# A change to a kernel

A Trainium2 kernel in Tile for eight cores. Each change is traced through the code before it is run; then its result is given, and at the end why.

## The inputs

From the reference program:

~~~python
D_MODEL = 2048
BATCH = 1
SEQ = 256
DEPTH = 2
GRID_W = 64
N_MIXERS = 2
HEAD_DIM = 128
A_HEADS = 16
A_KV_HEADS = 4
ROPE_THETA = 10000.0
A_Q_BLOCK = 128
A_QKV_WIDTH = (A_HEADS + 2 * A_KV_HEADS) * HEAD_DIM
B_GROUPS = ((128, 1), (512, 4), (2048, 16))
B_HEADS_PER_GROUP = 8
B_Q_BLOCK = 64
B_WIDTH = len(B_GROUPS) * B_HEADS_PER_GROUP * HEAD_DIM
B_QKV_WIDTH = 3 * B_WIDTH
REL_BUCKETS = 32
REL_MAX_DISTANCE = 1024
D_FF = 5632
CONV_WIDTH = 3
EPS = 1e-6
NEG_INF = -1e30
N_A_LAYERS = (DEPTH + 1) // 2
N_B_LAYERS = DEPTH // 2
kernel_name = "hybrid_axial_gqa_dilated_convffn_encoder"
_drawn_inputs = setup_float32
def setup_float32(seed: int = 0) -> dict:
    key = jax.random.key(0)
    ks = jax.random.split(key, 16)
    f32 = jnp.float32
    nrm = lambda k, shape, sc: jax.random.normal(k, shape, f32) * sc
    return {
        "x": jax.random.normal(ks[0], (BATCH, SEQ, D_MODEL), f32),
        "a_w_qkv": nrm(ks[1], (N_A_LAYERS, D_MODEL, A_QKV_WIDTH), D_MODEL ** -0.5),
        "a_w_o": nrm(ks[2], (N_A_LAYERS, A_HEADS * HEAD_DIM, D_MODEL), (A_HEADS * HEAD_DIM) ** -0.5),
        "a_q_gain": 1.0 + nrm(ks[3], (N_A_LAYERS, HEAD_DIM), 0.02),
        "a_k_gain": 1.0 + nrm(ks[4], (N_A_LAYERS, HEAD_DIM), 0.02),
        "b_w_qkv": nrm(ks[5], (N_B_LAYERS, D_MODEL, B_QKV_WIDTH), D_MODEL ** -0.5),
        "b_w_o": nrm(ks[6], (N_B_LAYERS, B_WIDTH, D_MODEL), B_WIDTH ** -0.5),
        "rel_bias": nrm(ks[7], (REL_BUCKETS, len(B_GROUPS) * B_HEADS_PER_GROUP), 0.5),
        "mix_norm": 1.0 + nrm(ks[8], (DEPTH, D_MODEL), 0.02),
        "ffn_norm": 1.0 + nrm(ks[9], (DEPTH, D_MODEL), 0.02),
        "w_up": nrm(ks[10], (DEPTH, D_MODEL, 2 * D_FF), D_MODEL ** -0.5),
        "conv_w": nrm(ks[11], (DEPTH, CONV_WIDTH, 2 * D_FF), CONV_WIDTH ** -0.5),
        "conv_b": nrm(ks[12], (DEPTH, 2 * D_FF), 0.01),
        "w_down": nrm(ks[13], (DEPTH, D_FF, D_MODEL), D_FF ** -0.5),
        "final_norm": 1.0 + nrm(ks[14], (D_MODEL,), 0.02),
    }
def setup_float32(seed=0):
    import zlib
    import numpy as np
    out = dict(_drawn_inputs(seed))
    spreads = {}
    factors = {'a_q_gain': 8.0,
     'a_k_gain': 8.0,
     'mix_norm': 8.0,
     'conv_b': 5.507,
     'final_norm': 21.625,
     'ffn_norm': 4.929,
     'rel_bias': 3.565}
    for name, (base, spread) in spreads.items():
        noise = np.random.default_rng([zlib.crc32(name.encode()), seed]).standard_normal(out[name].shape)
        drawn = base * np.exp(spread * noise) if base else spread * noise
        out[name] = __import__('jax').numpy.asarray(drawn.astype(out[name].dtype))
    for name, factor in factors.items():
        out[name] = (out[name] * factor).astype(out[name].dtype)
    return out
def setup_inputs():
    return {k: jnp.asarray(v).astype(jnp.bfloat16) for k, v in setup_float32(0).items()}
~~~

## The kernel

This version passes the check below.

~~~python
import math
import ml_dtypes
import numpy as np
import concourse.bass as bass
from concourse import mybir
BF = mybir.dt.bfloat16
F32 = mybir.dt.float32
F16 = mybir.dt.float16
I32 = mybir.dt.int32
ALU = mybir.AluOpType
ACTF = mybir.ActivationFunctionType
AX = mybir.AxisListType
G8 = [list(range(8))]
ALL = ("core_a", "core_b", "hbm")
EPS = 1e-6
SCALE = 128 ** -0.5
NEG = -1e30
FF = 704
def input_shard_spec():
    return {
        "a_w_o": (None, None, ALL),
        "b_w_o": (None, None, ALL),
        "w_down": (None, ALL, None),
        "ffn_norm": (None, ALL),
        "final_norm": (ALL,),
    }
def _bf(a):
    return np.ascontiguousarray(np.asarray(a, np.float32).astype(ml_dtypes.bfloat16))
def _bucket(rel):
    nb, max_exact = 16, 8
    base = np.where(rel > 0, nb, 0)
    n = np.abs(rel)
    nf = np.maximum(n, 1).astype(np.float32)
    large = max_exact + (
        np.log(nf / np.float32(max_exact)) / np.float32(math.log(1024 / max_exact)) * np.float32(nb - max_exact)
    ).astype(np.int32)
    large = np.minimum(large, nb - 1)
    return base + np.where(n < max_exact, n, large)
def _rope_tables():
    pos = np.arange(256)
    inv = (10000.0 ** (-np.arange(32, dtype=np.float64) / 32)).astype(np.float32)
    rows = (pos // 64).astype(np.float32)[:, None] * inv[None]
    cols = (pos % 64).astype(np.float32)[:, None] * inv[None]
    t = [np.cos(rows), np.cos(cols), -np.sin(rows), -np.sin(cols), np.sin(rows), np.sin(cols)]
    return np.stack(t, axis=1).astype(np.float32)
def kernel(tc, ins, outs):
    nc = tc.nc
    out = outs[0]
    pid = nc.sync.partition_id()
    ident_np = np.eye(128)
    c_ident = nc.inline_tensor(_bf(np.stack([ident_np, ident_np[::-1]], axis=1)), name="c_ident")
    c_identf = nc.inline_tensor(ident_np.astype(np.float32), name="c_identf")
    c_rope = nc.inline_tensor(np.ascontiguousarray(_rope_tables().reshape(2, 128, 6, 32).transpose(1, 0, 2, 3)), name="c_rope")
    delta = np.arange(511) - 255
    oh = np.zeros((32, 512), np.float32)
    oh[_bucket(delta), np.arange(511)] = 1.0
    c_oh = nc.inline_tensor(_bf(oh), name="c_oh")
    mk = np.full((24, 512), NEG, np.float32)
    for g, dil in enumerate((1, 4, 16)):
        ok = (np.abs(delta) <= 64 * dil) & (delta % dil == 0)
        mk[g * 8:(g + 1) * 8, :511][:, ok] = 0.0
    c_mask = nc.inline_tensor(mk, name="c_mask")
    with tc.sbuf_pool(name="const", bufs=1) as cp, tc.sbuf_pool(name="wts", bufs=1) as wp, \
            tc.sbuf_pool(name="big", bufs=1) as bp, tc.sbuf_pool(name="work", bufs=2) as kp, \
            tc.psum_pool(name="ps", bufs=7) as pp, tc.psum_pool(name="pw", bufs=1) as pw, \
            tc.tile_pool(name="dr", bufs=1, space=bass.MemoryType.DRAM) as dp:
        def bank(shape=(128, 512), dt=F32, name="bk"):
            return pp.tile(list(shape), dt, name=name, tag="bk")
        chain = []
        def after(inst, on, why):
            tc.add_manual_dep(inst.ins, on.ins.name, mybir.DependencyInfo(mybir.DependencyClass.Sync, mybir.DependencyReason.DATA), reason=why)
        def load(out_, in_, depth=3):
            d = nc.sync.dma_start(out=out_, in_=in_)
            if len(chain) >= depth:
                after(d, chain[-depth], "pace")
            chain.append(d)
            return d
        gates = {}
        def opens(name, inst):
            for d in gates.pop(name, []):
                after(d, inst, name)
        ordered = tc.manual_schedule(engines={mybir.EngineType.PE, mybir.EngineType.DVE, mybir.EngineType.Activation, mybir.EngineType.SP})
        ordered.__enter__()
        x_sb = [bp.tile([128, 2048], BF, name=f"x_sb{t}", tag=("A", "A2")[t]) for t in range(2)]
        ident = cp.tile([128, 2, 128], BF, name="ident")
        idb = ident[:, 0, :]
        flip = ident[:, 1, :]
        grow0 = cp.tile([16, 128], BF, name="grow0")
        grow = cp.tile([8, 128], BF, name="grow")
        rope = bp.tile([128, 2, 6, 32], F32, name="rope", tag="oy0")
        gqk = cp.tile([128, 2, 128], BF, name="gqk")
        nc.sync.dma_start(out=x_sb[0][:], in_=ins["x"][0, 0:128, :])
        nc.scalar.dma_start(out=ident[:], in_=c_ident[:, :, :])
        nc.scalar.dma_start(out=grow0[:], in_=ins["mix_norm"][0, :].rearrange("(k p) -> k p", p=128))
        nc.scalar.dma_start(out=gqk[:, 0, :], in_=ins["a_q_gain"][0, :].partition_broadcast(128))
        nc.scalar.dma_start(out=gqk[:, 1, :], in_=ins["a_k_gain"][0, :].partition_broadcast(128))
        nc.scalar.dma_start(out=rope[:], in_=c_rope[:, :, :, :])
        identf = cp.tile([128, 128], F32, name="identf")
        nc.scalar.dma_start(out=identf[:], in_=c_identf[:, :])
        wqa = wp.tile([128, 16, 512], BF, name="wqa", tag="wqa")
        aq = ins["a_w_qkv"]
        kv = pid // 2
        for c in range(4):
            rows = slice(c * 512, (c + 1) * 512)
            ks = slice(c * 4, (c + 1) * 4)
            nc.sync.dma_start(out=wqa[:, ks, 0:256], in_=aq[0, rows, bass.ds(pid * 256, 256)].rearrange("(k p) c -> p k c", p=128))
            nc.sync.dma_start(out=wqa[:, ks, 256:384], in_=aq[0, rows, bass.ds(kv * 128 + 2048, 128)].rearrange("(k p) c -> p k c", p=128))
            nc.sync.dma_start(out=wqa[:, ks, 384:512], in_=aq[0, rows, bass.ds(kv * 128 + 2560, 128)].rearrange("(k p) c -> p k c", p=128))
            if c == 0:
                nc.sync.dma_start(out=x_sb[1][:], in_=ins["x"][0, 128:256, :])
        def small(out_, in_):
            nc.sync.dma_start(out=out_, in_=in_)
        xres = cp.tile([128, 2, 256], BF, name="xres")
        small(xres[:], ins["x"][0, :, bass.ds(pid * 256, 256)].rearrange("(t p) c -> p t c", p=128))
        small(grow[0:4, :], ins["ffn_norm"][:, :].rearrange("l (k p) -> (l k) p", p=128))
        small(grow[4:6, :], ins["mix_norm"][1, bass.ds(pid * 256, 256)].rearrange("(k p) -> k p", p=128))
        small(grow[6:8, :], ins["final_norm"][:].rearrange("(k p) -> k p", p=128))
        onesw = bp.tile([128, 512], BF, name="onesw", tag="warm")
        nc.vector.memset(onesw[:], 1.0)
        onesf = cp.tile([128, 128], F32, name="onesf")
        nc.vector.memset(onesf[:], 1.0)
        oneb = cp.tile([128, 1], BF, name="oneb")
        nc.vector.memset(oneb[:], 1.0)
        nhalf = cp.tile([128, 4], F32, name="nhalf")
        nc.vector.memset(nhalf[:], -0.5)
        dummy = cp.tile([128, 1], F32, name="dummy")
        wbank = pw.tile([128, 512], F32, name="wbank")
        def warm(n, cols=512):
            a = onesw[:, 0:128]
            for _ in range(n):
                nc.tensor.matmul(wbank[:, 0:cols], a, onesw[:, 0:cols], start=True, stop=True)
        def preload(func):
            nc.scalar.activation(dummy[:], nhalf[:, 0:1], func)
        idh = cp.tile([128, 128], F16, name="idh")
        nc.vector.tensor_copy(idh[:], idb)
        ssx = cp.tile([128, 2], F32, name="ssx")
        junk = bp.tile([128, 2048], BF, name="junk", tag="hx0")
        xT = [bp.tile([128, 16, 128], BF, name=f"xT{t}", tag=("B", "B2")[t]) for t in range(2)]
        wqs = wqa[:].bitcast(F16)
        gTa = cp.tile([128, 16], F32, name="gTa")
        pq = [bank(), bank()]
        def x_in(t):
            nc.scalar.activation(junk[:], x_sb[t][:], ACTF.Square, accum_out=ssx[:, t:t + 1])
            for gk in range(2):
                pt = bank([128, 8, 128], BF)
                for k in range(8):
                    kb = gk * 8 + k
                    nc.tensor.transpose(pt[:, k, :], x_sb[t][:, kb * 128:(kb + 1) * 128], idb)
                nc.vector.tensor_copy(xT[t][:, gk * 8:(gk + 1) * 8, :], pt[:])
        def qkv_mm(c, t):
            for kb in range(c * 4, c * 4 + 4):
                nc.tensor.matmul(pq[t][:], xT[t][:, kb, :], wqs[:, kb, :], start=kb == 0, stop=kb == 15)
        def fold(c):
            for kb in range(c * 4, c * 4 + 4):
                nc.vector.tensor_scalar(wqs[:, kb, :], wqa[:, kb, :], gTa[:, kb:kb + 1], None, ALU.mult)
        preload(ACTF.Exp)
        x_in(0)
        pg = bank([128, 16], BF)
        nc.tensor.transpose(pg[:], grow0[:], idb[0:16, 0:16])
        nc.vector.tensor_copy(gTa[:], pg[:])
        fold(0)
        qkv_mm(0, 0)
        x_in(1)
        qkv_mm(0, 1)
        cg = bp.tile([128, 2, 3, 128], F32, name="cg", tag="act")
        sg = bp.tile([128, 2, 3, 128], F32, name="sg", tag="qkT")
        for t in range(2):
            for hh in range(3):
                gi = gqk[:, 0 if hh < 2 else 1, :].rearrange("p (a b c) -> p a b c", a=2, b=2)
                cv_ = cg[:, t, hh, :].rearrange("p (a b c) -> p a b c", a=2, b=2)
                sv_ = sg[:, t, hh, :].rearrange("p (a b c) -> p a b c", a=2, b=2)
                for b in range(2):
                    nc.gpsimd.tensor_tensor(cv_[:, :, b, :], rope[:, t, 0:2, :], gi[:, :, b, :], ALU.mult)
                    nc.gpsimd.tensor_tensor(sv_[:, :, b, :], rope[:, t, 2 + 2 * b:4 + 2 * b, :], gi[:, :, 1 - b, :], ALU.mult)
        rstd = cp.tile([128, 2], F32, name="rstd")
        rstd2 = cp.tile([128, 2], F32, name="rstd2")
        fold(1)
        for t in range(2):
            qkv_mm(1, t)
        nc.vector.tensor_scalar(rstd[:], ssx[:], 1.0 / 2048, EPS, ALU.mult, ALU.add)
        nc.vector.reciprocal(rstd2[:], rstd[:])
        nc.vector.tensor_scalar(rstd2[:], rstd2[:], 1.0 / 128, None, ALU.mult)
        nc.gpsimd.tensor_tensor(rstd[:], rstd[:], nhalf[:, 0:2], ALU.pow)
        fold(2)
        for t in range(2):
            qkv_mm(2, t)
        stok = cp.tile([128, 2], F32, name="stok")
        sinv = cp.tile([128, 2], F32, name="sinv")
        sbc = cp.tile([128, 256], F32, name="sbc")
        nc.vector.tensor_scalar(stok[:].bitcast(I32), rstd[:].bitcast(I32), 0x7F800000, None, ALU.bitwise_and)
        nc.vector.reciprocal(sinv[:], stok[:])
        for t in range(2):
            dg0 = kp.tile([128, 128], F32, name="dg")
            nc.vector.tensor_scalar(dg0[:], identf[:], stok[:, t:t + 1], None, ALU.mult)
            pb0 = bank([128, 128], F32)
            nc.tensor.matmul(pb0[:], onesf[:], dg0[:], start=True, stop=True)
            nc.scalar.copy(sbc[:, t * 128:(t + 1) * 128], pb0[:])
        fold(3)
        for t in range(2):
            qkv_mm(3, t)
        woa = [bp.tile([128, 8, 256], BF, name=f"woa{i}", tag=("A", "A2")[i]) for i in range(2)]
        crow = cp.tile([88, 128], BF, name="crow")
        cw = ins["conv_w"].rearrange("l t n -> (l t) n")
        cb = ins["conv_b"]
        aux = bp.tile([32, 2048], BF, name="aux", tag="B")
        oh_sb = aux[:, 0:512]
        ln = aux[0:24, 512:1024]
        mask_sb = aux[0:24, 1024:2048].bitcast(F32)
        rb = cp.tile([32, 24], BF, name="rb")
        smalls = []
        for gv in range(2):
            for lt in range(6):
                smalls.append((crow[gv * 30 + lt * 5:gv * 30 + lt * 5 + 5, :], cw[lt, bass.ds(pid * FF + gv * 5632, 640)].rearrange("(c p) -> c p", p=128)))
            smalls.append((crow[60:66, gv * 64:(gv + 1) * 64], cw[:, bass.ds(pid * FF + gv * 5632 + 640, 64)]))
            for l in range(2):
                smalls.append((crow[66 + gv * 10 + l * 5:71 + gv * 10 + l * 5, :], cb[l, bass.ds(pid * FF + gv * 5632, 640)].rearrange("(c p) -> c p", p=128)))
            smalls.append((crow[86:88, gv * 64:(gv + 1) * 64], cb[:, bass.ds(pid * FF + gv * 5632 + 640, 64)]))
        smalls += [(oh_sb, c_oh[:, :]), (mask_sb, c_mask[:, :]), (rb[:], ins["rel_bias"][:, :])]
        def some_small(n):
            for _ in range(min(n, len(smalls))):
                small(*smalls.pop(0))
        def load_up(l):
            w = wp.tile([128, 16, 2 * FF], BF, name=f"wup{l}", tag="wup")
            w5 = wp.tile([128, 16, 128], BF, name=f"w5{l}", tag="w5")
            for r in range(8):
                for gv in range(2):
                    d = load(w[:, r * 2:(r + 1) * 2, gv * FF:(gv + 1) * FF],
                         ins["w_up"][l, r * 256:(r + 1) * 256, bass.ds(pid * FF + gv * 5632, FF)].rearrange("(k p) c -> p k c", p=128))
                    if l == 0 and r >= 4:
                        gates.setdefault("up0", []).append(d)
                    some_small(2)
            return w, w5
        def load_down(l):
            w = wp.tile([128, 6, 2048], BF, name=f"wdn{l}", tag="wdn")
            for c in range(5):
                for h in range(2):
                    load(w[:, c, h * 1024:(h + 1) * 1024], ins["w_down"][l, c * 128:(c + 1) * 128, h * 1024:(h + 1) * 1024])
            load(w[0:64, 5, :], ins["w_down"][l, 640:704, :])
            return w
        for i in range(2):
            for h in range(2):
                load(woa[i][:, h * 4:h * 4 + 4], ins["a_w_o"][0, i * 1024 + h * 512:i * 1024 + h * 512 + 512].rearrange("(k p) c -> p k c", p=128))
                some_small(2)
        wup0 = load_up(0)
        some_small(99)
        qT = bp.tile([128, 3, 256], F32, name="qTa", tag="qTa")
        va = cp.tile([128, 2, 128], F16, name="va")
        cs = cp.tile([128, 2, 3], F32, name="cs")
        scq = cp.tile([128, 2, 2], F32, name="scq")
        nscq = cp.tile([128, 2, 2], F32, name="nscq")
        rq = [kp.tile([128, 3, 128], F32, name="t1", tag="wa") for _ in range(2)]
        rt = [kp.tile([128, 3, 128], F32, name="t2", tag="wb") for _ in range(2)]
        ptq = [bank([128, 3, 128], F32) for _ in range(2)]
        def head_ssq(t):
            for hh in (2, 0, 1):
                nc.scalar.activation(junk[:, hh * 128:(hh + 1) * 128], pq[t][:, hh * 128:(hh + 1) * 128], ACTF.Square, accum_out=cs[:, t, hh:hh + 1])
        def rope_mul(t, h0, h1):
            n = h1 - h0
            qk = pq[t][:, h0 * 128:h1 * 128]
            nc.vector.tensor_tensor(rq[t][:, h0:h1], qk.rearrange("p (h d) -> p h d", h=n), cg[:, t, h0:h1], ALU.mult)
            t2v = rt[t][:, h0:h1].rearrange("p h (a b c) -> p (h a) b c", a=2, b=2)
            qv = qk.rearrange("p (x b c) -> p x b c", x=2 * n, b=2)
            sgv = sg[:, t, h0:h1].rearrange("p h (a b c) -> p (h a) b c", a=2, b=2)
            for b in range(2):
                nc.vector.tensor_tensor(t2v[:, :, b, :], qv[:, :, 1 - b, :], sgv[:, :, b, :], ALU.mult)
        def rope_add(t, h0, h1):
            nc.vector.tensor_tensor(rq[t][:, h0:h1], rq[t][:, h0:h1], rt[t][:, h0:h1], ALU.add)
        def head_rstd(t):
            nc.vector.tensor_scalar(cs[:, t], cs[:, t], rstd2[:, t:t + 1], EPS, ALU.mult, ALU.add)
            nc.gpsimd.tensor_tensor(cs[:, t], cs[:, t], nhalf[:, 0:3], ALU.pow)
        def k_out(t):
            kk = kp.tile([128, 128], F32, name="kk", tag="dg")
            nc.vector.tensor_scalar(kk[:], rq[t][:, 2, :], cs[:, t, 2:3], rstd[:, t:t + 1], ALU.mult, ALU.mult)
            nc.tensor.transpose(ptq[t][:, 2, :], kk[:], identf[:])
            nc.scalar.copy(qT[:, 2, t * 128:(t + 1) * 128], ptq[t][:, 2])
        def q_out(t):
            for hh in range(2):
                nc.tensor.transpose(ptq[t][:, hh, :], rq[t][:, hh, :], identf[:])
            nc.scalar.copy(qT[:, 0:2, t * 128:(t + 1) * 128], ptq[t][:, 0:2])
        hres = cp.tile([128, 2, 256], F32, name="hres")
        gT = cp.tile([128, 8], F32, name="gT")
        head_ssq(0)
        rope_mul(0, 0, 3)
        head_rstd(0)
        rope_add(0, 0, 3)
        head_ssq(1)
        rope_mul(1, 2, 3)
        head_rstd(1)
        rope_add(1, 2, 3)
        prx = [bank([128, 2, 128], BF) for _ in range(2)]
        for t in range(2):
            for j in range(2):
                nc.tensor.transpose(prx[t][:, j, :], xres[:, t, j * 128:(j + 1) * 128], idb)
        pg = bank([128, 8], BF)
        nc.tensor.transpose(pg[:], grow[:], idb[0:8, 0:8])
        warm(2)
        q_out(0)
        warm(4)
        k_out(0)
        k_out(1)
        for t in range(2):
            nc.scalar.copy(hres[:, :, t * 128:(t + 1) * 128], prx[t][:])
            nc.scalar.activation(va[:, t, :], pq[t][:, 384:512], ACTF.Copy, scale=rstd[:, t:t + 1])
        rope_mul(1, 0, 2)
        rope_add(1, 0, 2)
        for t in range(2):
            nc.vector.tensor_scalar(scq[:, t], cs[:, t, 0:2], rstd[:, t:t + 1], SCALE, ALU.mult, ALU.mult)
        nc.vector.tensor_scalar(nscq[:], scq[:], -1.0, None, ALU.mult)
        def allgather(dst, src, stream):
            with tc.collective(replica_groups=G8, shared_outs=[dst], sems=1, stream=stream) as cc:
                (recv,) = cc.sems
                inc = cc.remote_dma_broadcast_einops(dst, src, remote_sem=recv, repeat="R p f -> S p R f")
                cc.wait_inc(recv, inc, acquire=[dst])
        def alltoall(dst, src, stream):
            with tc.collective(replica_groups=G8, shared_outs=[dst], sems=1, stream=stream) as cc:
                (recv,) = cc.sems
                inc = cc.remote_dma_broadcast_einops(dst, src, remote_sem=recv, rearrange="R p (S f) -> S p R f")
                cc.wait_inc(recv, inc, acquire=[dst])
        psc = [[bank([128, 256], F32) for _ in range(2)] for _ in range(2)]
        pA = [kp.tile([128, 2, 256], F16, name="pA", tag="wa") for _ in range(2)]
        mxA = cp.tile([128, 2, 2], F32, name="mxA")
        lsA = cp.tile([128, 2, 2], F32, name="lsA")
        pTA = [kp.tile([128, 2, 2, 128], F16, name="pT", tag="wb") for _ in range(2)]
        def a_max(t, hh):
            m = mxA[:, t, hh:hh + 1]
            nc.vector.tensor_reduce(m, psc[t][hh][:], AX.X, ALU.max)
            nc.vector.tensor_tensor(m, m, nscq[:, t, hh:hh + 1], ALU.mult)
            nc.scalar.activation(pA[t][:, hh, :], psc[t][hh][:], ACTF.Exp, bias=m, scale=scq[:, t, hh:hh + 1], accum_out=lsA[:, t, hh:hh + 1])
        def a_norm(t, hh):
            nc.vector.reciprocal(lsA[:, t, hh:hh + 1], lsA[:, t, hh:hh + 1])
            nc.vector.tensor_scalar(pA[t][:, hh, :], pA[t][:, hh, :], lsA[:, t, hh:hh + 1], None, ALU.mult)
        oall = [None, None]
        def a_tail(t):
            pt = bank([128, 2, 2, 128], F16)
            for kb in range(2):
                for hh in range(2):
                    nc.tensor.transpose(pt[:, kb, hh, :], pA[t][:, hh, kb * 128:(kb + 1) * 128], idh[:])
            nc.vector.tensor_copy(pTA[t][:, 0], pt[:, 0])
            nc.scalar.copy(pTA[t][:, 1], pt[:, 1])
            po = bank([128, 256], F32)
            for kb in range(2):
                nc.tensor.matmul(po[:], va[:, kb, :], pTA[t][:, kb].rearrange("p h q -> p (h q)"), start=kb == 0, stop=kb == 1)
            osend = kp.tile([128, 256], F16, name="osend", tag="wc")
            nc.vector.tensor_copy(osend[:], po[:])
            orecv = bp.tile([128, 8, 256], F16, name=f"oall{t}", tag=f"oy{t}")
            allgather(orecv[:], osend[:], f"s{t}")
            oall[t] = orecv
        def a_scores(t):
            for hh in range(2):
                nc.tensor.matmul(psc[t][hh][:], qT[:, hh, t * 128:(t + 1) * 128], qT[:, 2, :], start=True, stop=True)
        a_scores(0)
        a_max(0, 0)
        a_max(0, 1)
        q_out(1)
        a_scores(1)
        nc.vector.tensor_copy(gT[:], pg[:])
        a_norm(0, 0)
        a_max(1, 0)
        a_norm(0, 1)
        warm(3)
        a_tail(0)
        a_max(1, 1)
        a_norm(1, 0)
        a_norm(1, 1)
        warm(3)
        a_tail(1)
        warm(5)
        preload(ACTF.Silu)
        def wo_mm(w, xall, nper, t, kb_of):
            ph = [bank([128, 128], F32) for _ in range(2)]
            for j in range(2):
                n = 0
                for r in range(8):
                    for m in range(nper):
                        nc.tensor.matmul(ph[j][:], w(kb_of(r, m))[:, j * 128:(j + 1) * 128], xall[:, r, m * 128:(m + 1) * 128],
                                         start=n == 0, stop=n == 8 * nper - 1)
                        n += 1
            return ph
        def wo_stage(w, xall, nper, t, kb_of, gain_col, stream, hd):
            ph = wo_mm(w, xall, nper, t, kb_of)
            msg = kp.tile([128, 258], F16, name="msg", tag="msgj0")
            sq = kp.tile([128, 2, 128], BF, name="sq", tag="sqj0")
            ts = slice(t * 128, (t + 1) * 128)
            for j in range(2):
                nc.vector.tensor_tensor(hres[:, j, ts], ph[j][:], hres[:, j, ts], ALU.add)
                nc.scalar.activation(sq[:, j, :], hres[:, j, ts], ACTF.Square)
                nc.vector.scalar_tensor_tensor(msg[:, j * 128:(j + 1) * 128], hres[:, j, ts], gT[:, gain_col + j:gain_col + j + 1], sbc[:, ts], ALU.mult, ALU.mult)
            pss = bank([128, 1], F32)
            for j in range(2):
                mm = nc.tensor.matmul(pss[:], sq[:, j, :], oneb[:], start=j == 0, stop=j == 1)
            opens("up0", mm)
            nc.scalar.copy(msg[:, 256:258].bitcast(F32), pss[:])
            recv = bp.tile([128, 8, 258], F16, name=f"hx{t}", tag=f"hx{t}")
            allgather(recv[:].bitcast(F32), msg[:].bitcast(F32), stream)
            hd.append(recv)
        def rstd_row(recv_ssq, dst_row, t):
            nc.vector.tensor_reduce(dst_row, recv_ssq, AX.X, ALU.add)
            nc.vector.tensor_scalar(dst_row, dst_row, 1.0 / 2048, EPS, ALU.mult, ALU.add)
            nc.gpsimd.tensor_tensor(dst_row, dst_row, nhalf[:, 0:1], ALU.pow)
            nc.vector.tensor_tensor(dst_row, dst_row, sinv[:, t:t + 1], ALU.mult)
        def rstd_diag(dst_row):
            dg = kp.tile([128, 128], F32, name="dg")
            nc.vector.tensor_scalar(dg[:], identf[:], dst_row, None, ALU.mult)
            return dg
        def rstd_bc(dg, dst_col):
            pb = bank([128, 128], F32)
            nc.tensor.matmul(pb[:], onesf[:], dg[:], start=True, stop=True)
            nc.scalar.copy(dst_col, pb[:])
        def ssq_view(recv, off):
            return recv[:, :, off:off + 2].bitcast(F32).rearrange("p r o -> p (r o)")
        def up_stage(l, hx, w, mid=None):
            rrow = kp.tile([128, 2], F32, name="rrow")
            rbc = kp.tile([128, 256], F32, name="rbc")
            pu = [bank([128, 2, 256], F32) for _ in range(6)]
            def lhs(i, gv, kb):
                if i < 5:
                    return w[0][:, kb, gv * FF + i * 128:gv * FF + (i + 1) * 128]
                return w[1][:, kb, :]
            act = bp.tile([128, 6, 256], F16, name=f"act{l}", tag="act")
            nc.gpsimd.memset(act[64:128, 5, :], 0.0)
            for r in range(8):
                for gv in range(2):
                    nc.vector.tensor_copy(w[1][:, 2 * r:2 * r + 2, gv * 64:(gv + 1) * 64], w[0][:, 2 * r:2 * r + 2, gv * FF + 640:gv * FF + 704])
                if r == 7:
                    rstd_row(ssq_view(hx[1], 256), rrow[:, 1:2], 1)
                    dgs.append(rstd_diag(rrow[:, 1:2]))
                for i in range(6):
                    for gv in range(2 if i < 5 else 1):
                        for j in range(2):
                            mm = nc.tensor.matmul(pu[i][:, gv, 0:128], lhs(i, gv, 2 * r + j), hx[0][:, r, j * 128:(j + 1) * 128],
                                                  start=r == 0 and j == 0 and gv == 0, stop=r == 7 and j == 1, skip_group_check=True)
                if r == 1:
                    rstd_row(ssq_view(hx[0], 256), rrow[:, 0:1], 0)
                    dgs = [rstd_diag(rrow[:, 0:1])]
            rstd_bc(dgs[0], rbc[:, 0:128])
            if mid is not None:
                mid()
            order = (5, 0, 1, 2, 3, 4)
            st = {}
            def wcol(i, gv, tap):
                if i < 5:
                    col = gv * 30 + l * 15 + tap * 5 + i if tap < 3 else 66 + gv * 10 + l * 5 + i
                else:
                    col = 60 + l * 3 + tap if tap < 3 else 86 + l
                return cvT[:, col:col + 1]
            def conv1(i):
                for gv in range(2 if i < 5 else 1):
                    us = kp.tile([128, 256], F32, name=f"us{gv}")
                    nc.vector.tensor_tensor(us[:], pu[i][:, gv, :], rbc[:], ALU.mult)
                    c = kp.tile([128, 256], F32, name=f"cv{gv}", bufs=3)
                    bias = wcol(i, gv, 3) if i == 5 else 0.0
                    nc.scalar.activation(c[:], us[:], ACTF.Identity, bias=bias, scale=wcol(i, gv, 1))
                    d = None
                    if i in (0, 1, 2, 3):
                        d = kp.tile([128, 256], F32, name=f"cd{gv}", tag=("wa", "wb")[gv])
                        nc.scalar.activation(d[:], us[:], ACTF.Identity, scale=wcol(i, gv, 2))
                    st[i, gv] = (us, c, d)
            def conv2(i):
                for gv in range(2 if i < 5 else 1):
                    us, c, d = st[i, gv]
                    nc.vector.scalar_tensor_tensor(c[:, 1:256], us[:, 0:255], wcol(i, gv, 0), c[:, 1:256], ALU.mult, ALU.add)
                    if d is not None:
                        nc.gpsimd.tensor_tensor(c[:, 0:255], c[:, 0:255], d[:, 1:256], ALU.add)
                    else:
                        nc.vector.scalar_tensor_tensor(c[:, 0:255], us[:, 1:256], wcol(i, gv, 2), c[:, 0:255], ALU.mult, ALU.add)
            def silu(i):
                c = st[i, 0][1]
                if i < 5:
                    nc.scalar.activation(c[:], c[:], ACTF.Silu, bias=wcol(i, 0, 3))
                else:
                    nc.scalar.activation(c[0:64, :], c[0:64, :], ACTF.Silu)
                    vl = kp.tile([128, 256], F32, name="vl", tag="wc")
                    nc.scalar.copy(vl[0:64, :], c[64:128, :])
                    st[i, 1] = vl
            def glu(i):
                c = st[i, 0][1]
                if i < 5:
                    nc.vector.scalar_tensor_tensor(act[:, i, :], st[i, 1][1][:], wcol(i, 1, 3), c[:], ALU.add, ALU.mult)
                else:
                    nc.vector.tensor_tensor(act[0:64, 5, :], c[0:64, :], st[i, 1][0:64, :], ALU.mult)
            for n, i in enumerate(order):
                for gv in range(2 if i < 5 else 1):
                    for r in range(8):
                        for j in range(2):
                            nc.tensor.matmul(pu[i][:, gv, 128:256], lhs(i, gv, 2 * r + j), hx[1][:, r, j * 128:(j + 1) * 128],
                                             start=False, stop=r == 7 and j == 1, skip_group_check=True)
                    if n == 0 and gv == 0:
                        rstd_bc(dgs[1], rbc[:, 128:256])
                if n > 1:
                    silu(order[n - 2])
                conv1(i)
                if n > 1:
                    glu(order[n - 2])
                if n > 0:
                    conv2(order[n - 1])
            silu(order[4])
            conv2(order[5])
            glu(order[4])
            silu(order[5])
            glu(order[5])
            return act
        def down_mm(j, act, w, pd, cs_):
            for c in cs_:
                for s_ in range(8):
                    nc.tensor.matmul(pd[s_ // 2][:, s_ % 2, :], w[:, c, s_ * 256 + j * 128:s_ * 256 + (j + 1) * 128], act[:, c, :],
                                     start=c == 5 and s_ % 2 == 0, stop=c == 4, skip_group_check=True)
        def down_send(l, j, pd):
            snd = bp.tile([128, 8, 256], F16, name=f"snd{l}{j}", tag="B" if j == 0 else "B2")
            for s2 in range(4):
                if s2 % 2 == 0:
                    nc.scalar.copy(snd[:, 2 * s2:2 * s2 + 2, :], pd[s2][:])
                else:
                    nc.vector.tensor_copy(snd[:, 2 * s2:2 * s2 + 2, :], pd[s2][:])
            rcv = bp.tile([128, 8, 256], F16, name=f"rcv{l}{j}", tag="A" if j == 0 else "A2")
            alltoall(rcv[:], snd[:].rearrange("p s f -> p (s f)"), f"s{j}")
            return rcv
        def down_reduce(j, rcv, gain_col):
            pr = bank([128, 256], F32)
            for r in range(8):
                nc.tensor.matmul(pr[:], idh[:], rcv[:, r, :], start=r == 0, stop=r == 7)
            nc.vector.tensor_tensor(hres[:, j, :], pr[:], hres[:, j, :], ALU.add)
            msg = kp.tile([128, 260], F16, name=f"msgj{j}")
            sq = kp.tile([128, 256], BF, name=f"sqj{j}")
            nc.scalar.activation(sq[:], hres[:, j, :], ACTF.Square)
            nc.vector.scalar_tensor_tensor(msg[:, 0:256], hres[:, j, :], gT[:, gain_col + j:gain_col + j + 1], sbc[:], ALU.mult, ALU.mult)
            return msg, sq
        def ssq_mm(sqs):
            pss = bank([128, 2], F32)
            for t in range(2):
                for j in range(2):
                    nc.tensor.matmul(pss[:, t:t + 1], sqs[j][:, t * 128:(t + 1) * 128], oneb[:], start=j == 0, stop=j == 1)
            return pss
        hx = []
        for t in range(2):
            wo_stage(lambda kb: woa[kb // 8][:, kb % 8], oall[t], 2, t, lambda r, m: 2 * r + m, 0, f"s{t + 2}", hx)
        cvT = cp.tile([128, 88], F32, name="cvT")
        lines = dp.tile([24, 512], BF, name="lines")
        def mid0():
            pc = bank([128, 88], BF)
            nc.tensor.transpose(pc[:], crow[:], idb[0:88, 0:88])
            nc.vector.tensor_copy(cvT[:], pc[:])
            pl = bank([24, 512], F32)
            nc.tensor.matmul(pl[:], rb[:], oh_sb, start=True, stop=True)
            nc.vector.tensor_tensor(ln, pl[:], mask_sb, ALU.add)
            small(lines[:], ln)
        wdn = load_down(0)
        nc.gpsimd.memset(wdn[64:128, 5, :], 0.0)
        act = up_stage(0, hx, wup0, mid0)
        wqb = wp.tile([128, 16, 9, 128], BF, name="wqb", tag="wqb")
        wqv = wqb[:].rearrange("p (r j) n c -> p r j n c", j=2)
        for j in range(2):
            for j9 in (0, 1, 3, 4, 6, 7, 2, 5, 8):
                src = ins["b_w_qkv"][0, :, bass.ds(pid * 128 + j9 * 1024, 128)].rearrange("(r j p) c -> p r j c", j=2, p=128)
                for h in range(2):
                    load(wqv[:, h * 4:h * 4 + 4, j, j9, :], src[:, h * 4:h * 4 + 4, j, :], depth=4)
        mflip = cp.tile([128, 3, 384], BF, name="mflip")
        for g in range(3):
            base_ap = lines[bass.ds(pid + g * 8, 1), 0:384]
            small(mflip[:, g, :], bass.AP(base_ap.tensor, base_ap.offset, [[1, 128], [1, 384]], dep_tracking_offset=0))
        wob = wp.tile([128, 24, 256], BF, name="wob", tag="wqa")
        for c in range(4):
            d = load(wob[:, c * 6:(c + 1) * 6], ins["b_w_o"][0, c * 768:(c + 1) * 768].rearrange("(k p) c -> p k c", p=128))
            gates.setdefault("qkv1", []).append(d)
        preload(ACTF.Exp)
        wup1 = load_up(1)
        pd = [bank([128, 2, 256], F32) for _ in range(4)]
        down_mm(0, act, wdn, pd, (5, 0, 1, 2, 3, 4))
        rcv0 = down_send(0, 0, pd)
        pd = [bank([128, 2, 256], F32) for _ in range(4)]
        down_mm(1, act, wdn, pd, (5, 0, 1, 2))
        msg0, sq0 = down_reduce(0, rcv0, 4)
        hj = [bp.tile([128, 8, 256], F16, name="hj0", tag="hx0"), bp.tile([128, 8, 260], F16, name="hj1", tag="hx1")]
        allgather(hj[0][:].bitcast(F32), msg0[:, 0:256].bitcast(F32), "s2")
        down_mm(1, act, wdn, pd, (3, 4))
        rcv1 = down_send(0, 1, pd)
        wdn = load_down(1)
        pqk = [bank([128, 2, 256], F32) for _ in range(3)]
        pv = [bank([128, 384], F32) for _ in range(2)]
        def qk_mm(j, g, c):
            for r in range(8):
                mm = nc.tensor.matmul(pqk[g][:, c, :], wqb[:, 2 * r + j, 3 * g + c, :], hj[j][:, r, 0:256],
                                 start=j == 0 and c == 0 and r == 0, stop=j == 1 and r == 7, skip_group_check=True)
                if j == 1:
                    opens("qkv1", mm)
        def v_mm(j, t):
            for r in range(8):
                nc.tensor.matmul(pv[t][:].rearrange("p (g d) -> p g d", g=3), hj[j][:, r, t * 128:(t + 1) * 128],
                                 wqb[:, 2 * r + j, :, :].rearrange("p (g c) d -> p g c d", c=3)[:, :, 2, :],
                                 start=j == 0 and r == 0, stop=j == 1 and r == 7)
        qk_mm(0, 0, 0)
        qk_mm(0, 0, 1)
        msg1, sq1 = down_reduce(1, rcv1, 4)
        qk_mm(0, 1, 0)
        pss = ssq_mm((sq0, sq1))
        nc.vector.tensor_copy(msg1[:, 256:260].bitcast(F32), pss[:])
        allgather(hj[1][:].bitcast(F32), msg1[:].bitcast(F32), "s3")
        qk_mm(0, 1, 1)
        qk_mm(0, 2, 0)
        qk_mm(0, 2, 1)
        v_mm(0, 0)
        v_mm(0, 1)
        rrow = kp.tile([128, 2], F32, name="rrow")
        rbc = kp.tile([128, 256], F32, name="rbc")
        sv = hj[1][:, :, 256:260].bitcast(F32)
        dgs = []
        for t in range(2):
            rstd_row(sv[:, :, t], rrow[:, t:t + 1], t)
            dgs.append(rstd_diag(rrow[:, t:t + 1]))
        qk_mm(1, 0, 0)
        qk_mm(1, 0, 1)
        for t in range(2):
            rstd_bc(dgs[t], rbc[:, t * 128:(t + 1) * 128])
        rbq = kp.tile([128, 256], F32, name="rbq", tag="cv0", bufs=3)
        nc.vector.tensor_scalar(rbq[:], rbc[:], SCALE, None, ALU.mult)
        qkT = bp.tile([128, 3, 2, 256], F16, name="qkT", tag="qkT")
        vb = bp.tile([128, 2, 3, 128], F16, name="vb", tag="qTa")
        def qk_out(g):
            nc.vector.tensor_tensor(qkT[:, g, 0, :], pqk[g][:, 0, :], rbq[:], ALU.mult)
            nc.vector.tensor_tensor(qkT[:, g, 1, :], pqk[g][:, 1, :], rbc[:], ALU.mult)
        qk_out(0)
        for g in range(1, 3):
            qk_mm(1, g, 0)
            qk_mm(1, g, 1)
            qk_out(g)
        psA = [None, None]
        psB = [None, None]
        pB = [kp.tile([128, 3, 256], F16, name="pB", tag="wa") for _ in range(2)]
        lsB = [None, None]
        def b_scores(t):
            psA[t] = bank([128, 2, 256], F32)
            psB[t] = bank([128, 256], F32)
            for g in range(3):
                dst = psA[t][:, g, :] if g < 2 else psB[t][:]
                nc.tensor.matmul(dst, qkT[:, g, 0, t * 128:(t + 1) * 128], qkT[:, g, 1, :], start=True, stop=False)
                nc.tensor.matmul(dst, flip, mflip[:, g, 128 - 128 * t:384 - 128 * t], start=False, stop=True)
        def b_max(t):
            mx3 = kp.tile([128, 2], F32, name="mx3")
            nc.vector.tensor_reduce(mx3[:, 0:1], psA[t][:], AX.XY, ALU.max)
            nc.vector.tensor_reduce(mx3[:, 1:2], psB[t][:], AX.X, ALU.max)
            mx = kp.tile([128, 1], F32, name="mxB")
            nc.vector.tensor_reduce(mx[:], mx3[:], AX.X, ALU.max)
            nc.vector.tensor_scalar(mx[:], mx[:], -1.0, None, ALU.mult)
            lsB[t] = kp.tile([128, 2], F32, name="lsB")
            nc.scalar.activation(pB[t][:, 0:2, :], psA[t][:], ACTF.Exp, bias=mx[:], accum_out=lsB[t][:, 0:1])
            nc.scalar.activation(pB[t][:, 2, :], psB[t][:], ACTF.Exp, bias=mx[:], accum_out=lsB[t][:, 1:2])
        def b_norm(t):
            l1 = kp.tile([128, 1], F32, name="l1")
            nc.vector.tensor_tensor(l1[:], lsB[t][:, 0:1], lsB[t][:, 1:2], ALU.add)
            nc.vector.reciprocal(l1[:], l1[:])
            nc.vector.tensor_scalar(pB[t][:], pB[t][:], l1[:], None, ALU.mult)
        yall = [None, None]
        def b_tail(t):
            pt = bank([128, 3, 2, 128], F16)
            pT = kp.tile([128, 3, 2, 128], F16, name="pTB", tag="wb")
            for g in range(3):
                for kb in range(2):
                    nc.tensor.transpose(pt[:, g, kb, :], pB[t][:, g, kb * 128:(kb + 1) * 128], idh[:])
            nc.vector.tensor_copy(pT[:, 0:2], pt[:, 0:2])
            nc.scalar.copy(pT[:, 2], pt[:, 2])
            po = bank([128, 3, 128], F32)
            for g in range(3):
                for kb in range(2):
                    nc.tensor.matmul(po[:, g, :], vb[:, kb, g, :], pT[:, g, kb, :], start=kb == 0, stop=kb == 1)
            ysend = kp.tile([128, 384], F16, name="ysend", tag="wc")
            nc.vector.tensor_copy(ysend[:], po[:].rearrange("p g q -> p (g q)"))
            yall[t] = bp.tile([128, 8, 384], F16, name=f"yall{t}", tag=f"oy{t}")
            allgather(yall[t][:], ysend[:], f"s{t}")
        for t in range(2):
            v_mm(1, t)
            nc.scalar.activation(vb[:, t].rearrange("p g d -> p (g d)"), pv[t][:], ACTF.Copy, scale=rrow[:, t:t + 1])
            b_scores(t)
            b_max(t)
            if t == 0:
                b_norm(0)
        b_tail(0)
        b_norm(1)
        b_tail(1)
        preload(ACTF.Silu)
        hx = []
        for t in range(2):
            wo_stage(lambda kb: wob[:, kb], yall[t], 3, t, lambda r, m: m * 8 + r, 2, f"s{t + 2}", hx)
        nc.gpsimd.memset(wdn[64:128, 5, :], 0.0)
        act = up_stage(1, hx, wup1)
        def fdown_mm(t, pd, cs_):
            for c in cs_:
                for s_ in range(8):
                    for j in range(2):
                        nc.tensor.matmul(pd[s_ // 2][:, s_ % 2, j, :], wdn[:, c, s_ * 256 + j * 128:s_ * 256 + (j + 1) * 128], act[:, c, t * 128:(t + 1) * 128],
                                         start=c == 5 and s_ % 2 == 0 and j == 0, stop=c == 4, skip_group_check=True)
        def fsend(t, pd):
            snd = bp.tile([128, 8, 256], F16, name=f"fsnd{t}", tag=("B", "B2")[t])
            for s2 in range(4):
                src = pd[s2][:].rearrange("p s j f -> p s (j f)")
                if s2 % 2 == 0:
                    nc.scalar.copy(snd[:, 2 * s2:2 * s2 + 2, :], src)
                else:
                    nc.vector.tensor_copy(snd[:, 2 * s2:2 * s2 + 2, :], src)
            rcv = bp.tile([128, 8, 256], F16, name=f"frcv{t}", tag=("A", "A2")[t])
            alltoall(rcv[:], snd[:].rearrange("p s f -> p (s f)"), f"s{t}")
            return rcv
        def freduce(t, rcv):
            pr = bank([128, 2, 128], F32)
            ts = slice(t * 128, (t + 1) * 128)
            for r in range(8):
                nc.tensor.matmul(pr[:].rearrange("p j f -> p (j f)"), idh[:], rcv[:, r, :], start=r == 0, stop=r == 7)
            msg = kp.tile([128, 2, 128], F16, name="msgf", tag="msgj0")
            sq = kp.tile([128, 2, 128], BF, name="sqf", tag="sqj0")
            for j in range(2):
                nc.vector.tensor_tensor(hres[:, j, ts], pr[:, j, :], hres[:, j, ts], ALU.add)
                nc.scalar.activation(sq[:, j, :], hres[:, j, ts], ACTF.Square)
                nc.vector.scalar_tensor_tensor(msg[:, j, :], hres[:, j, ts], gT[:, 6 + j:7 + j], sbc[:, ts], ALU.mult, ALU.mult)
            fin = kp.tile([128, 258], F16, name="fin", tag="wc")
            pf = bank([128, 2, 128], F16)
            for j in range(2):
                nc.tensor.transpose(pf[:, j, :], msg[:, j, :], idh[:])
            pss = bank([128, 1], F32)
            for j in range(2):
                nc.tensor.matmul(pss[:], sq[:, j, :], oneb[:], start=j == 0, stop=j == 1)
            nc.vector.tensor_copy(fin[:, 0:256], pf[:].rearrange("p j f -> p (j f)"))
            nc.scalar.copy(fin[:, 256:258].bitcast(F32), pss[:])
            frecv = bp.tile([128, 8, 258], F16, name=f"frecv{t}", tag=f"hx{t}")
            allgather(frecv[:].bitcast(F32), fin[:].bitcast(F32), f"s{t + 2}")
            return frecv
        def fout(t, frecv):
            fr = kp.tile([128, 1], F32, name="fr")
            rstd_row(ssq_view(frecv, 256), fr[:], t)
            osb = bp.tile([128, 2048], BF, name=f"osb{t}", tag=("oy0", "oy1")[t])
            nc.vector.tensor_scalar(osb[:].rearrange("p (r f) -> p r f", r=8), frecv[:, :, 0:256], fr[:], None, ALU.mult)
            nc.sync.dma_start(out=out[0, t * 128:(t + 1) * 128, :], in_=osb[:])
        pd = [bank([128, 2, 2, 128], F32) for _ in range(4)]
        fdown_mm(0, pd, (5, 0, 1, 2, 3, 4))
        rcv0 = fsend(0, pd)
        pd = [bank([128, 2, 2, 128], F32) for _ in range(4)]
        fdown_mm(1, pd, (5, 0, 1, 2))
        fr0 = freduce(0, rcv0)
        fdown_mm(1, pd, (3, 4))
        rcv1 = fsend(1, pd)
        fout(0, fr0)
        fr1 = freduce(1, rcv1)
        fout(1, fr1)
        ordered.__exit__(None, None, None)
~~~

## The check

Each version is built for the chip and then run in the instruction-level simulator with its race detector on. The run must end, and the outputs must be finite and agree with the reference within bounds. A version can fail by a data race, a semaphore race, a deadlock, NaN or inf, wrong values, a read of memory that it has not written, or a refusal by the build. The simulator fills memory that was never written with NaN and refuses most reads of bytes that still belong to an earlier tile. Tile gives a tile its slot at its first write; tiles of one tag take their slots in the order in which the code first writes them, while other ready work may be reordered; a deadlock over slots is found when the kernel is built.

## Change 1, to the kernel above

~~~diff
--- before.py
+++ after.py
@@ -154,11 +154,13 @@
             for kb in range(c * 4, c * 4 + 4):
                 nc.vector.tensor_scalar(wqs[:, kb, :], wqa[:, kb, :], gTa[:, kb:kb + 1], None, ALU.mult)
         preload(ACTF.Exp)
+        warm(8)
         x_in(0)
         pg = bank([128, 16], BF)
         nc.tensor.transpose(pg[:], grow0[:], idb[0:16, 0:16])
         nc.vector.tensor_copy(gTa[:], pg[:])
         fold(0)
+        warm(5)
         qkv_mm(0, 0)
         x_in(1)
         qkv_mm(0, 1)
@@ -251,8 +253,8 @@
         rq = [kp.tile([128, 3, 128], F32, name="t1", tag="wa") for _ in range(2)]
         rt = [kp.tile([128, 3, 128], F32, name="t2", tag="wb") for _ in range(2)]
         ptq = [bank([128, 3, 128], F32) for _ in range(2)]
-        def head_ssq(t):
-            for hh in (2, 0, 1):
+        def head_ssq(t, heads):
+            for hh in heads:
                 nc.scalar.activation(junk[:, hh * 128:(hh + 1) * 128], pq[t][:, hh * 128:(hh + 1) * 128], ACTF.Square, accum_out=cs[:, t, hh:hh + 1])
         def rope_mul(t, h0, h1):
             n = h1 - h0
@@ -265,9 +267,11 @@
                 nc.vector.tensor_tensor(t2v[:, :, b, :], qv[:, :, 1 - b, :], sgv[:, :, b, :], ALU.mult)
         def rope_add(t, h0, h1):
             nc.vector.tensor_tensor(rq[t][:, h0:h1], rq[t][:, h0:h1], rt[t][:, h0:h1], ALU.add)
-        def head_rstd(t):
-            nc.vector.tensor_scalar(cs[:, t], cs[:, t], rstd2[:, t:t + 1], EPS, ALU.mult, ALU.add)
-            nc.gpsimd.tensor_tensor(cs[:, t], cs[:, t], nhalf[:, 0:3], ALU.pow)
+        def head_rstd(h0, h1):
+            c = cs[:, :, h0:h1]
+            nc.vector.tensor_tensor(c, c, rstd2[:].unsqueeze(2).to_broadcast([128, 2, h1 - h0]), ALU.mult)
+            nc.vector.tensor_scalar(c, c, EPS, None, ALU.add)
+            nc.gpsimd.tensor_tensor(c, c, nhalf[:].rearrange("p (t h) -> p t h", t=2)[:, :, 0:h1 - h0], ALU.pow)
         def k_out(t):
             kk = kp.tile([128, 128], F32, name="kk", tag="dg")
             nc.vector.tensor_scalar(kk[:], rq[t][:, 2, :], cs[:, t, 2:3], rstd[:, t:t + 1], ALU.mult, ALU.mult)
@@ -279,32 +283,30 @@
             nc.scalar.copy(qT[:, 0:2, t * 128:(t + 1) * 128], ptq[t][:, 0:2])
         hres = cp.tile([128, 2, 256], F32, name="hres")
         gT = cp.tile([128, 8], F32, name="gT")
-        head_ssq(0)
-        rope_mul(0, 0, 3)
-        head_rstd(0)
-        rope_add(0, 0, 3)
-        head_ssq(1)
-        rope_mul(1, 2, 3)
-        head_rstd(1)
-        rope_add(1, 2, 3)
         prx = [bank([128, 2, 128], BF) for _ in range(2)]
         for t in range(2):
             for j in range(2):
                 nc.tensor.transpose(prx[t][:, j, :], xres[:, t, j * 128:(j + 1) * 128], idb)
         pg = bank([128, 8], BF)
         nc.tensor.transpose(pg[:], grow[:], idb[0:8, 0:8])
+        head_ssq(0, (2,))
+        rope_mul(0, 0, 3)
+        head_ssq(1, (2,))
+        head_rstd(2, 3)
+        rope_add(0, 0, 3)
+        warm(3)
+        q_out(0)
+        rope_mul(1, 2, 3)
+        rope_add(1, 2, 3)
+        head_ssq(0, (0, 1))
+        head_ssq(1, (0, 1))
         warm(2)
-        q_out(0)
-        warm(4)
         k_out(0)
         k_out(1)
-        for t in range(2):
-            nc.scalar.copy(hres[:, :, t * 128:(t + 1) * 128], prx[t][:])
-            nc.scalar.activation(va[:, t, :], pq[t][:, 384:512], ACTF.Copy, scale=rstd[:, t:t + 1])
+        head_rstd(0, 2)
         rope_mul(1, 0, 2)
         rope_add(1, 0, 2)
-        for t in range(2):
-            nc.vector.tensor_scalar(scq[:, t], cs[:, t, 0:2], rstd[:, t:t + 1], SCALE, ALU.mult, ALU.mult)
+        nc.vector.scalar_tensor_tensor(scq[:], cs[:, :, 0:2], SCALE, rstd[:].unsqueeze(2).to_broadcast([128, 2, 2]), ALU.mult, ALU.mult)
         nc.vector.tensor_scalar(nscq[:], scq[:], -1.0, None, ALU.mult)
         def allgather(dst, src, stream):
             with tc.collective(replica_groups=G8, shared_outs=[dst], sems=1, stream=stream) as cc:
@@ -349,23 +351,26 @@
             for hh in range(2):
                 nc.tensor.matmul(psc[t][hh][:], qT[:, hh, t * 128:(t + 1) * 128], qT[:, 2, :], start=True, stop=True)
         a_scores(0)
+        q_out(1)
         a_max(0, 0)
         a_max(0, 1)
-        q_out(1)
         a_scores(1)
+        for t in range(2):
+            nc.scalar.activation(va[:, t, :], pq[t][:, 384:512], ACTF.Copy, scale=rstd[:, t:t + 1])
+        a_norm(0, 0)
+        a_norm(0, 1)
+        warm(2)
+        a_tail(0)
+        a_max(1, 0)
+        a_max(1, 1)
         nc.vector.tensor_copy(gT[:], pg[:])
-        a_norm(0, 0)
-        a_max(1, 0)
-        a_norm(0, 1)
-        warm(3)
-        a_tail(0)
-        a_max(1, 1)
         a_norm(1, 0)
         a_norm(1, 1)
-        warm(3)
-        a_tail(1)
-        warm(5)
-        preload(ACTF.Silu)
+        nc.scalar.copy(hres[:, :, 0:128], prx[0][:])
+        nc.scalar.copy(hres[:, :, 128:256], prx[1][:])
+        hx = []
+        def wo_a(t):
+            wo_stage(lambda kb: woa[kb // 8][:, kb % 8], oall[t], 2, t, lambda r, m: 2 * r + m, 0, f"s{t + 2}", hx)
         def wo_mm(w, xall, nper, t, kb_of):
             ph = [bank([128, 128], F32) for _ in range(2)]
             for j in range(2):
@@ -530,9 +535,11 @@
                 for j in range(2):
                     nc.tensor.matmul(pss[:, t:t + 1], sqs[j][:, t * 128:(t + 1) * 128], oneb[:], start=j == 0, stop=j == 1)
             return pss
-        hx = []
-        for t in range(2):
-            wo_stage(lambda kb: woa[kb // 8][:, kb % 8], oall[t], 2, t, lambda r, m: 2 * r + m, 0, f"s{t + 2}", hx)
+        warm(6)
+        wo_a(0)
+        a_tail(1)
+        preload(ACTF.Silu)
+        wo_a(1)
         cvT = cp.tile([128, 88], F32, name="cvT")
         lines = dp.tile([24, 512], BF, name="lines")
         def mid0():
~~~

### Trace

1. Hunks in order.
   - `warm(8)` before `x_in(0)` and `warm(5)` before `qkv_mm(0, 0)`: extra PE matmuls into `wbank`, pool `pw`.
   - `head_ssq(t, heads)`: same reads of `pq[t]`, writes to `junk` and `cs`, now with the head list passed in.
   - `head_rstd(h0, h1)`: covers both t at once, on `cs[:, :, h0:h1]`, with `rstd2` broadcast and a rearranged `nhalf`.
   - The q/k block: `prx` and `pg` transposes come first, `q_out(0)` moves, the loop holding the `hres` copies and the `va` activations goes, and `scq` becomes one instruction.
   - The attention block: `q_out(1)` moves ahead of `a_max(0, 0)`, `va` moves behind `a_scores(1)`, the `gT` copy moves behind `a_max(1, 1)`, and the `hres` copies move behind `a_norm(1, 1)`.
   - `wo_a` is defined there and called later; `a_tail(1)` and `preload(ACTF.Silu)` move between `wo_a(0)` and `wo_a(1)`.

2. Warm matmuls. `onesw` is filled by `nc.vector.memset(onesw[:], 1.0)` before any of them. `wbank` has its own pool with `bufs=1`, so these take none of the seven `bk` slots. 128 x 512 fp32 is 2 KiB per partition, one bank, as the Trainium skill's PSUM page allows for one matmul. Closed by the memset line.

3. `head_rstd` shapes. For (2, 3), `c` is [128, 2, 1], the broadcast `rstd2` is [128, 2, 1], and `nhalf` as [128, 2, 2] cut to `0:1` is [128, 2, 1]. For (0, 2) all three are [128, 2, 2]. `nhalf` has four columns and all are -0.5. GpSimd touches only SBUF. The arithmetic is cs * rstd2 + EPS, then the power, as before. Are the inputs written? Head 2 of both t is filled by `head_ssq(0, (2,))` and `head_ssq(1, (2,))` before `head_rstd(2, 3)`; heads 0 and 1 are filled before `head_rstd(0, 2)`. Values agree.

4. `scq`: (cs * SCALE) * rstd, [128, 2, 2] on all operands; the product of the old two-scalar form. All operands lie in SBUF, so no PSUM input limit is involved.

5. Slots of tag `bk`: seven, by `tc.psum_pool(name="ps", bufs=7)`. Which tiles hold one when `a_scores(0)` is reached? Each of these tiles, none above 2 KiB per partition, takes one bank, and keeps it from its first write until its last accessor.
   - `pq[0]`, `pq[1]`: first written in `qkv_mm`; last read is now `nc.scalar.activation(va[:, t, :], pq[t][:, 384:512], ...)`, placed after `a_scores(1)`. Two slots.
   - `prx[0]`, `prx[1]`: written by the transposes; last read is now `nc.scalar.copy(hres[:, :, 0:128], prx[0][:])` and its twin after `a_norm(1, 1)`. Two more, total 4.
   - `pg` of [128, 8]: last read `nc.vector.tensor_copy(gT[:], pg[:])`, after `a_max(1, 1)`. Total 5.
   - `ptq[0]`: first written in `q_out(0)`, total 6; last read is the copy in `k_out(0)`.
   - `ptq[1]`: first written by the transpose in `k_out(1)`, total 7; last read is the copy in `q_out(1)`.
   The earlier `pt`, `pg` of [128, 16] and `pb0` tiles are evacuated before this point. So the seventh slot is filled at `k_out(1)`, and this still fits.

6. `a_scores(0)` then writes two new tiles. `psc[0][0]` takes the slot of `ptq[0]`, which frees once the `k_out(0)` copy is done. The holders are then `pq[0]`, `pq[1]`, `prx[0]`, `prx[1]`, `pg`, `ptq[1]`, `psc[0][0]`: seven. `psc[0][1]`, for `hh` = 1 of the same loop, is an eighth. Which instruction can release a slot for it?

7. Engine order is fixed by `tc.manual_schedule(engines={PE, DVE, Activation, SP})`. Candidates:
   - `ptq[1]`: needs the two transposes of `q_out(1)`, PE instructions written after `a_scores(0)`. PE is stopped at the `hh` = 1 matmul, which precedes them. Not reachable.
   - `pq[0]`, `pq[1]`: need the `va` activations. On ACT, these follow the `q_out(1)` copy (waiting for those transposes) and the Exp of `a_max(0, 1)`, which reads `psc[0][1]` itself. Not reachable.
   - `prx[0]`, `prx[1]`: the ACT copies come later still.
   - `pg`: the DVE copy follows `nc.vector.tensor_reduce(m, psc[t][hh][:], ...)` of `a_max(0, 1)`, which reads `psc[0][1]`. Not reachable.
   - `psc[0][0]`: last read by the Exp of `a_max(0, 0)`, which on ACT stands behind the `q_out(1)` copy. Not reachable.
   Every releaser stands behind the instruction that wants the slot: a cycle.

8. Does the earlier code have the same count? There `hres` copies and `va` came right after `k_out(1)`, and `rope_mul(1, 0, 2)` before the scores, so `pq[0]`, `pq[1]`, `prx[0]` and `prx[1]` were all released without needing anything from the scores. At its `a_scores(0)` only `pg`, `ptq[1]` and the two `psc` tiles were held, four of seven. The count of seven at `k_out(1)` occurs there too, consistent with the pool size. The removed loop was the releaser.

9. Could the order be relaxed? GpSimd is the only compute engine outside the manual set, and it reads no PSUM. First writes within a tag follow code order anyway, and no later tile would help.

10. SBUF tags: `wa` runs `rq[0]`, `rq[1]`, `pA[0]`, `pA[1]` on two slots; `pA[0]` replaces `rq[0]`, read last in `k_out(0)`, and `pA[1]` replaces `rq[1]`, read last in `q_out(1)`, ahead of `a_max(1, 0)`. No cycle from that tag.

11. The late block: `wo_stage` is defined before `wo_a(0)` is called, `gT` and `hres` are written before it, and `oall[1]` is set in `a_tail(1)` before `wo_a(1)`. Sound by name and order.

12. Weighing: values, shapes and names hold up. The one fault is the slot demand of eight against seven at the second score matmul of `a_scores(0)`, with every release queued behind it. It holds on every schedule, and a slot deadlock is found while the kernel is built. The forecast is a deadlock.

Verdict before the run: it deadlocks (chance of passing: 4 in 100).

### Result

The version deadlocked.

~~~text
concourse.bass_interp.DeadlockException: Deadlock detected!
Tile bk_439 (needed by I-449, InstMatmult from kernel.py::352) is waiting for a slot of tag 'bk' (without tag= or offset=, a tile's tag is its name) of pool 'ps' (bufs=7); all of that tag's slots are held by bk_169, bk_170, bk_385, bk_388, bk_389, bk_394, bk_438.
Tile act1_1789 (needed by I-1790, InstMemset from kernel.py::425) is waiting for a slot of tag 'act' of pool 'big' (bufs=1); all of that tag's slots are held by act0_652.
If the tiles on a line above must be live at the same time, raise bufs= for their tag or give some of them another tag.
Core 0, ins I-367, InstDMACopy from kernel.py::73 deadlocked waiting for instruction I-550, InstMatmult from kernel.py::395 to complete in instruction I-367
Core 0, ins I-368, InstDMACopy from kernel.py::73 deadlocked waiting for instruction I-550, InstMatmult from kernel.py::395 to complete in instruction I-368
Core 0, ins I-368, InstDMACopy from kernel.py::73 deadlocked waiting for instruction I-367, InstDMACopy from kernel.py::73 to start in instruction I-368
Core 0, ins I-369, InstDMACopy from kernel.py::73 deadlocked waiting for instruction I-368, InstDMACopy from kernel.py::73 to start in instruction I-369
Core 0, ins I-371, InstDMACopy from kernel.py::73 deadlocked waiting for instruction I-550, InstMatmult from kernels/tile_ow
~~~

## Trying a fix

Steps 5 to 7 hold: I-449 wants psc[0][1] (bk_439). By creation order the holders are likely pq (bk_169, bk_170), ptq[1] (bk_385), prx (bk_388, bk_389), pg (bk_394) and psc[0][0] (bk_438). Writing prx and pg later keeps the late copies.

~~~diff
--- before.py
+++ after.py
@@ -284,10 +284,4 @@
         hres = cp.tile([128, 2, 256], F32, name="hres")
         gT = cp.tile([128, 8], F32, name="gT")
-        prx = [bank([128, 2, 128], BF) for _ in range(2)]
-        for t in range(2):
-            for j in range(2):
-                nc.tensor.transpose(prx[t][:, j, :], xres[:, t, j * 128:(j + 1) * 128], idb)
-        pg = bank([128, 8], BF)
-        nc.tensor.transpose(pg[:], grow[:], idb[0:8, 0:8])
         head_ssq(0, (2,))
         rope_mul(0, 0, 3)
@@ -362,4 +356,10 @@
         warm(2)
         a_tail(0)
+        prx = [bank([128, 2, 128], BF) for _ in range(2)]
+        for t in range(2):
+            for j in range(2):
+                nc.tensor.transpose(prx[t][:, j, :], xres[:, t, j * 128:(j + 1) * 128], idb)
+        pg = bank([128, 8], BF)
+        nc.tensor.transpose(pg[:], grow[:], idb[0:8, 0:8])
         a_max(1, 0)
         a_max(1, 1)
~~~

At the second score matmul the demand falls to five: two pq, ptq[1] and two psc. Before a_scores(1) finishes it is six, with ptq[1] freed by q_out(1). After a_tail(0) at most psc[1], pt, po, both prx and pg are live, seven, and none of their readers needs wo_a(0). The remaining risk is a fault in the reordered collectives that the deadlock hid; values should be unchanged. Chance of passing: 88 in 100.

The patched version passed the check.

The run confirms that first writes of `prx` and `pg` after `a_tail(0)` leave enough slots, and it shows no second fault; the patched version was not run on a chip. The patch cures the fault and keeps the late `hres` and `gT` copies. It gives up the early transposes on PE. By count, moving just the `hres` copies ahead of `a_scores(0)` would also fit; that was not run.

## Why change 1 failed

A bank is held from its tile's first write to its last access, and `tc.manual_schedule` fixes PE, DVE and Activation in code order. When every slot of the tag can only be freed by an instruction queued behind the one that wants a slot, none is ever freed. The rule comes from the code and the build's message. Before the change, the loop of `hres` copies and `va` activations right after `k_out(1)` protected these lines.

On a chip. The build stops while the instructions are being ordered, so no program exists and nothing reaches a chip.

The trace in hindsight. The forecast was right, and steps 5 to 7 decided it. Step 8's recount holds too: the earlier code also reaches seven at `k_out(1)`, but then falls to four at its `a_scores(0)`.

The first result settles the slot question only. The pass of the patched version bears on the rest: the shapes and values of steps 3 and 4 and the late block of step 11 stay in it, and no second fault showed.

To carry over. When a change moves the first write or the last use of pooled tiles under a fixed engine order, count the live tiles of the tag at each first write. Where that count exceeds `bufs`, check that some release does not depend on the instruction that needs the slot, directly or through an engine's queue.
